# A change to a kernel

A Trainium2 kernel in raw Bass. Each change is traced through the code before it is run; then its result is given, and at the end why.

## The inputs

From the reference program:

~~~python
D_MODEL = 1024
BATCH = 1
SEQ = 512
DEPTH = 2
CHUNK = 64
N_MIXERS = 2
RWKV_HEAD = 64
RWKV_HEADS = D_MODEL // RWKV_HEAD
DECAY_LORA = 64
AAA_LORA = 64
MV_LORA = 32
GATE_LORA = 160
GN_EPS = 64e-5
CONV_WIDTH = 31
FFN_CONV_WIDTH = 3
D_FF = 2816
MEM_TOKENS = 256
XATTN_HEADS = 4
XATTN_HEAD_DIM = D_MODEL // XATTN_HEADS
NORM_EPS = 1e-6
LN_EPS = 1e-5
DEPTH_2 = 1
Q_BLOCK = 128
GLA_HEADS = 4
GLA_DK = 64
GLA_DV = 128
GLA_LOWRANK = 16
GLA_TAU = 16.0
FOX_HEADS = 8
FOX_HD = 64
CONV_W = 3
EPS = 1e-6
GLA_WIDTH = GLA_HEADS * GLA_DV
FOX_WIDTH = FOX_HEADS * FOX_HD
IN_SPLITS = (GLA_HEADS * GLA_DK, GLA_HEADS * GLA_DK, GLA_WIDTH, GLA_WIDTH, GLA_LOWRANK,
             FOX_WIDTH, FOX_WIDTH, FOX_WIDTH, FOX_HEADS, D_MODEL, D_MODEL)
IN_COLS = sum(IN_SPLITS)
IN_OFFSETS = tuple(int(v) for v in np.cumsum(IN_SPLITS)[:-1])
_drawn_inputs = setup_inputs
def setup_inputs(seed=0):
    out = dict(first_inputs(seed))
    for name, value in second_inputs(seed + 1).items():
        if name != "x":
            out[name + "_2"] = value
    return out
def setup_inputs(seed=0):
    import zlib
    import numpy as np
    out = dict(_drawn_inputs(seed))
    spreads = {}
    factors = {'mem_norm_g': 4.211,
     'norm_xattn_g': 6.365,
     'rwkv_w1': 2.908,
     'rwkv_w2': 2.832,
     'rwkv_ln_b': 3.326,
     'conv_b_in': 4.234,
     'conv_ln_b': 4.352,
     'conv_b_out': 2.736,
     'norm_mix_g_2': 3.566,
     'gla_alpha_b_2': 3.462,
     'gla_out_norm_g_2': 8.0,
     'fox_q_norm_g_2': 8.0,
     'fox_k_norm_g_2': 8.0,
     'gate_b_2': 3.801,
     'norm_ffn_g_2': 12.033,
     'conv_b_2': 16.646,
     'norm_final_g_2': 7.821}
    for name, (base, spread) in spreads.items():
        noise = np.random.default_rng([zlib.crc32(name.encode()), seed]).standard_normal(out[name].shape)
        drawn = base * np.exp(spread * noise) if base else spread * noise
        out[name] = __import__('jax').numpy.asarray(drawn.astype(out[name].dtype))
    for name, factor in factors.items():
        out[name] = (out[name] * factor).astype(out[name].dtype)
    return out
~~~

## The kernel

This version passes the check below. Parts that the changes do not touch are left out, as marked.

~~~python
from contextlib import ExitStack
import numpy as np
import concourse.bass as bass
from concourse import mybir
F32 = mybir.dt.float32
F32R = mybir.dt.float32r
ALU = mybir.AluOpType
ACT = mybir.ActivationFunctionType
AX = mybir.AxisListType
P = 128
D = 1024
KT = D // P
T = 512
MEM = 256
# ... lines 15 to 23 left out
ODD = 2
# ... lines 25 to 44 left out
MIXES = "kwagrv"
# ... lines 46 to 69 left out
    core = [(ss // 16 == tt // 16) & (ss < tt),
            (ss // 16 == tt // 16) & (tt < ss),
            (ss // 32 == tt // 32) & (ss // 16 != tt // 16) & (tt < ss),
            (ss // 32 != tt // 32) & (tt < ss),
            ss < tt, ss <= tt, ss == tt]
# ... lines 75 to 98 left out
class Chain:
    def __init__(self, eng, sem):
        self.eng, self.sem, self.base, self.n, self.at = eng, sem, 0, 0, None
# ... lines 102 to 104 left out
    def wait(self, back=0):
        v = self.base + self.n - back
        self.eng.wait_ge(self.sem, v if self.at is None else self.at + v)
    def enter(self, i, stride):
        self.base, self.n, self.at = self.base + self.n, 0, i * stride
    def leave(self, rounds, stride):
        assert self.n == stride, (self.n, stride)
        self.base, self.n, self.at = self.base + stride * rounds, 0, None
class Placed:
    def __init__(self, first, count, others):
        self.first, self.count, self.others = first, count, others
    def __getitem__(self, key):
        return (self.first if key[1] < self.count else self.others)[key]
class Plan:
    def __init__(self):
        self.total, self.first = {}, {}
# ... lines 121 to 129 left out
def build_program(nc, dram):
# ... lines 131 to 150 left out
            plan.take("kv1", tile=12)
            plan.take("kv1b", tile=4)
# ... lines 153 to 155 left out
            plan.take("kv0", tile=16)
# ... lines 157 to 179 left out
    with ctx:
        cursor = [2048]
        def size(shape):
            return 4 * int(np.prod(shape[1:]))
        def at(name, shape, dtype, offset):
            assert offset + size(shape) <= nc.sbuf_usable_end, (name, offset)
            return nc.alloc_sbuf_tensor_at(name, shape, dtype, offset=offset)
        def place(name, shape, dtype=F32):
            t = at(name, shape, dtype, cursor[0])
            cursor[0] += (size(shape) + 31) // 32 * 32
            return t
# ... lines 191 to 195 left out
        xt_at = cursor[0]
        xt = place("xt", [P, KT, T + 1])
        act_at = cursor[0]
        act_odd = place("act_odd", [P, KT, T], F32R)
        cursor[0] += 16384 + 256
        uph, upl = (at("up" + n, [P, KT, T], F32R, act_at + 160 + 16384 * j) for j, n in enumerate("hl"))
        acth, actl = Placed(act_odd, ODD, uph), upl
# ... lines 203 to 205 left out
        omu = at("omu", [P, 7 * KT], F32, 229120)
        tmp_at = cursor[0]
        tmp = place("tmp", [P, 2, T])
        sq_at = cursor[0]
        sq = place("sq", [P, 2, T])
        rstd_at = cursor[0]
        rstd = place("rstd", [P, T])
        zone = cursor[0]
# ... lines 214 to 221 left out
        cursor[0] = zone
        seqs = place("seqs", [P, 5, 16, 4, CH])
        seq = {n: seqs[:, j] for j, n in enumerate("wakrv")}
        v_at = cursor[0] - 16384
        yx_at = cursor[0]
        mixl = {0: place("mixl", [P, KT, T], F32R), 1: actl, 2: at("mixl_a", [P, KT, T], F32R, zone + 16384)}
        mixh = {0: at("mixh", [P, KT, T], F32R, v_at), 1: acth, 2: at("mixh_w", [P, KT, T], F32R, zone)}
        MIX_TO = {"k": 1, "w": 2, "a": 0, "g": 2, "r": 0, "v": 1}
        bsel = at("bsel", [P, 4, P], F32, rstd_at)
        gmidh = place("gmidh", [P, 2, T], F32R)
        gmidl = place("gmidl", [P, 2, T], F32R)
        mid_at = cursor[0]
        bonus = place("bonus", [8, 2, T])
        midh, midl = at("midh", [P, T], F32R, mid_at), at("midl", [P, T], F32R, mid_at + 2048)
        mid_all, gmid_all = at("mid_all", [P, T], F32, mid_at + 2048), at("gmid_all", [P, 2, T], F32, mid_at - 4096)
        plast = place("plast", [P, 16, 4])
        selk = place("selk", [P, 4, 8])
        kk, cs = (at("prep_" + n, [P, 4, T], F32, xt_at + 8192 * j) for j, n in enumerate(("kk", "cs")))
# ... lines 240 to 243 left out
        def core(name, shape):
            r = next(r for r in room if r[0] + size(shape) <= r[1])
            r[0] += size(shape)
            return at("core_" + name, shape, F32, r[0] - size(shape))
# ... lines 248 to 251 left out
        ND, AN0, CC, AT, TF, XX, UU, SS, VS = (both(n, 4) for n in ("nd", "an", "cc", "at", "tf", "x", "u", "s", "vs"))
        T1M, TBZ, WRE = both("t1m", 3, 4), both("tbz", 3, 4), both("wre", 4, 3)
        AN_NEXT, AN, BE, KTV, WA, WR, AK = (both(n, 2, 4) for n in ("an_next", "an12", "be", "ktv", "wa", "wr", "ak"))
        c_post = at("c_post", [P, 5, P], F32, yx_at)
        grs = at("grs", [P, KT, T], F32, zone + 16384)
        bselr = at("bselr", [8, 4, P], F32R, yx_at + 14336)
        bonus_h, bonus_l = (at("bonus_" + n, [8, 2, T], F32R, zone + 8192 + 4096 * j) for j, n in enumerate("hl"))
        cursor[0] = zone
        keys = place("keys", [P, KT, MEM])
        vals = place("vals", [P, KT, MEM])
        vtok = place("vtok", [P, 2, D])
        cursor[0] += 4096
# ... lines 264 to 270 stand in the diff
        assert cursor[0] == yx_at
        cursor[0] = yx_at + 2048
        meml = place("meml", [P, KT, MEM], F32R)
        meml_end = cursor[0]
        headh = Placed(at("head_odd", [P, KT, T], F32R, meml_end + 352), ODD,
                       at("headh", [P, KT, T], F32R, meml_end + 512))
        headl = at("headl", [P, KT, T], F32R, zone + 32768)
        cursor[0] = zone
        hidh, hidl = place("hidh", [P, FT, T], F32R), place("hidl", [P, FT, T], F32R)
        cu_at = cursor[0]
        cu = place("cu", [P, 4, T + 2])
        firsth, firstl = (at("first" + n, [P, KT, T], F32R, zone + 49504 + 16384 * j) for j, n in enumerate("hl"))
        assert act_at % 512 == 32 and zone % 512 == 192
        cg, cv, sg = (place("ffn_" + n, [P, 2, T]) for n in ("cg", "cv", "sg"))
        acc_y, acc_x = (at("acc_" + n, [P, T], F32, cu_at + 8256 + 2048 * j) for j, n in enumerate("yx"))
        cursor[0] = zone + 49152
        ub = place("ub", [P, KT, T])
        glu = place("glu", [P, KT, T])
        cursor[0] = meml_end
        gp = place("gp", [P, KT, T + CONVW - 1])
        diag = [place("diag1", [P, PETAPS, P])]
        cursor[0] = zone + 24576
        cursor[0] += 4096
        diag.insert(0, place("diag0", [P, PETAPS, P]))
        assert cursor[0] <= zone + 32768
        cursor[0] = zone
# ... lines 297 to 303 left out
        ket_at = cursor[0]
        ket = place("ket", [P, 4, 256])
        hyb_at = cursor[0]
# ... lines 307 to 310 left out
        assert cursor[0] <= 229120
        over = zone + 8192
        ls, le = at("ls", [P, 3, T], F32, over), at("le", [P, 3, T], F32, over + 6144)
        eb = at("eb", [P, 2, T], F32, over + 12288)
        enb = at("enb", [P, 2, T], F32, over + 6144)
        sct = at("sct", [P, 2, T], F32, over)
        states = at("gla_states", [P, NCH - 1, 2, P], F32, over + 4096)
        frs = at("frs", [P, 2, T], F32, over + 12288)
        fp = at("fox_p", [P, 2, 10 * P], F32, zone)
        fpt = at("fox_pt", [P, 2, 10 * P], F32, zone + 10240)
        yh, yl = at("yh", [P, KT, T], F32R, zone), at("yl", [P, KT, T], F32R, zone + 16384)
        gmask = hyb[:, T:T + P]
        hybr = at("hybr", [P, CONST_COLS["c_hybrid"]], F32R, hyb_at)
        ident_r, fmask_r = hybr[:, 0:P], hybr[:, T + P:T + 2 * P]
        cumh, cuml = (at("cum" + n, [P, T], F32R, ket_at + 2048 * j) for j, n in enumerate("hl"))
# ... lines 326 to 335 left out
        def key_square(j):
            return sq[:, j, :] if j < 2 else tmp[:, j - 2, :] if j < 4 else kk[:, j - 4, :]
# ... lines 338 to 349 left out
        val_ready, hi_ready, lo_ready = sem("val_ready"), sem("hi_ready"), sem("lo_ready")
# ... lines 351 to 361 left out
        mean_pe, var_pe, post_v, post_sq, post_ln, post_a, post_y, bonus_pe, bonus_split = (
            sem(n) for n in ("mean_pe", "var_pe", "post_v", "post_sq", "post_ln", "post_a", "post_y", "bonus_pe", "bonus_split"))
# ... lines 364 to 366 left out
        mem_in, mem_out, mem_back = sem("mem_in"), sem("mem_out"), sem("mem_back")
# ... lines 368 to 407 left out
        def _(sp):
            for j in range(4):
                sp.dma_start(xt[:, 2 * j:2 * j + 2, 1:T + 1], dram["x"][:, 2 * j:2 * j + 2, :]).then_inc(x_in[j], 16)
            sp.dma_start(common[:, :], dram["c_common"]).then_inc(common_in, 16)
            sp.dma_start(par[:, 0:NPAR], dram["par"]).then_inc(par_in, 16)
            with sp.Fori(0, UNITS // SLOTS) as i:
                for s in range(SLOTS):
                    sp.wait_ge(split_done, i * SLOTS + s + 1)
                    sp.dma_start(raw[:, s, :], dram["weights"][i * SLOTS + s]).then_inc(raw_in[s], 16)
            for k in (0, 2, 4, 6):
                sp.wait_ge(x_ready, plan("down2", "x") + SC + KT + k + 2)
                sp.dma_start(dram["out"][:, k:k + 2, 0:HALF], xt[:, k:k + 2, 1:HALF + 1]).then_inc(out_in, 16)
            for k in (2, 6):
                sp.wait_ge(x_ready, plan("down2", "x") + SC + 2 * KT + 1 + k + 2)
                sp.dma_start(dram["out"][:, k:k + 2, HALF:T], xt[:, k:k + 2, HALF + 1:T + 1]).then_inc(out_in, 16)
# ... lines 423 to 463 left out
        def _(pe):
# ... lines 465 to 482 left out
            def part(stage, k):
                pe.wait_ge(lo_ready, plan(stage, "split") + k + 1 + SC)
            def dense(stage, source, hi, lo, n=T, units=None, skip=0, also=None):
                u0, t0 = UNIT0[stage] + skip, plan(stage, "tile") + skip
                with pe.Fori(0, (units or dict(STREAM)[stage]) // SLOTS) as i:
                    for s in range(SLOTS):
                        split_unit(i * SLOTS + (u0 + s))
                        free_bank(i * SLOTS + (t0 + s))
                        for k in range(KT):
                            if s == 0:
                                part(source, k)
                            mm = product(bank[(t0 + s) % 4][:, 0:n], (u0 + s) % SLOTS, k,
                                         hi[:, k, 0:n], lo[:, k, 0:n], k == 0, k == KT - 1, rest=rest_at(hi, k))
                        mm.then_inc(units_used, 1)
                        if also:
                            also(i, s)
            def apart(t):
                pe.transpose(bank[t % 4][:, 0:P], ident, ident)
            def tile(stage, j, source, hi, lo, n=T, behind_plain=False):
                u, t = UNIT0[stage] + j, plan(stage, "tile") + j
                split_unit(u)
                free_bank(t)
                if behind_plain:
                    apart(t)
                for k in range(KT):
                    part(source, k)
                    ins = product(bank[t % 4][:, 0:n], u % SLOTS, k, hi[:, k, 0:n], lo[:, k, 0:n],
                                  k == 0, k == KT - 1, rest=rest_at(hi, k))
                ins.then_inc(units_used, 1)
# ... lines 512 to 791 left out
            with pe.Fori(0, NCH - 2) as i:
# ... lines 793 to 839 left out
            for j in range(KT):
                tile("o", j, "post", acth, actl)
                if j == 1:
                    norm_total("norm_mem0", MEM)
            def values_by_token(l):
                for mt in range(2):
                    for c in range(2):
                        for j in range(4):
                            ins = pe.transpose(bank[4 + 2 * mt + c][:, j * P:(j + 1) * P],
                                               vals[:, 4 * c + j, mt * P:(mt + 1) * P], ident)
                        ins.then_inc(vt_mm, 1)
# ... lines 851 to 857 stand in the diff
            def attention(l):
                def scores(h):
                    for tt in range(4):
                        for k in range(2):
                            ins = pe.matmul(bank[4 + tt // 2][:, (tt % 2) * MEM:(tt % 2 + 1) * MEM],
                                            query[:, 2 * h + k, tt * P:(tt + 1) * P], keys[:, 2 * h + k, :],
                                            start=(k == 0), stop=(k == 1))
# ... lines 865 to 869 left out
                if l == 0:
                    dense("q0", "norm_x0", acth, actl, units=4)
# ... lines 872 to 878 left out
                else:
# ... lines 880 to 882 left out
                    tile("q1", 1, "norm_x1", headh, headl, behind_plain=True)
# ... lines 884 to 915 left out
                tile(f"xo{l}", 0, f"heads{l}", headh, headl, behind_plain=True)
                for j in range(1, KT):
                    tile(f"xo{l}", j, f"heads{l}", headh, headl)
            def ffn(l):
# ... lines 920 to 924 left out
                tile(up, 1, norm, firsth, firstl, behind_plain=True)
                tile(up, 2, norm, firsth, firstl)
                dense(up, norm, uph, upl, units=2 * FT - 4, skip=3)
# ... lines 928 to 930 left out
            def convolution():
# ... lines 932 to 946 left out
                norm_total("norm_conv")
                tile("cin", 1, "norm_conv", acth, actl, behind_plain=True)
                for j in range(2, 8):
                    tile("cin", j, "norm_conv", acth, actl)
                for k in range(2, 6):
                    taps(k)
                    for j in (4 + 2 * k, 5 + 2 * k):
# ... lines 954 to 965 stand in the diff
            def hybrid():
                t0 = plan("in2", "tile")
                tile("in2", 0, "norm_h", acth, actl)
                pe.wait_ge(acc_ready, 1)
                pe.matmul(bank[4][:, :], ones, acc_x[:, :], start=True, stop=True)
                pe.matmul(bank[5][:, :], ones, acc_y[:, :], start=True, stop=True).then_inc(sum_mm, 1)
                def inner(skip, n):
                    dense("in2", "norm_h", acth, actl, units=n, skip=skip)
                tile("in2", 1, "norm_h", acth, actl, behind_plain=True)
# ... lines 975 to 993 left out
                tile("in2", 17, "norm_h", acth, actl, behind_plain=True)
# ... lines 995 to 999 left out
                def chunk_kv(c):
                    if c >= 4:
                        pe.wait_ge(kv_ready, c - 3)
                    r = slice(64 * (c % 2), 64 * (c % 2) + 64)
# ... lines 1004 to 1012 left out
                def gla_scores(h):
                    r, p = slice(64 * (h % 2), 64 * (h % 2) + 64), h // 2
                    if h >= 2:
                        pe.wait_ge(gla_scale, h - 1)
                    for tt in range(4):
                        t_ = slice(tt * P, (tt + 1) * P)
                        ins = pe.matmul(bank[4 + h % 2][:, t_], gqk[r, 2 + p, t_], gqk[r, p, t_], start=True, stop=True)
                    ins.then_inc(gs_mm, 1)
                def gla_head(h):
                    r, p = slice(64 * (h % 2), 64 * (h % 2) + 64), h // 2
# ... lines 1023 to 1138 left out
            def last_down():
                u0, t0 = UNIT0["down2"], plan("down2", "tile")
                for m in range(KT - 1):
                    free_bank(t0 + m)
                    for k in range(FT):
# ... lines 1144 to 1146 left out
                        if m == 0:
                            part("up2", k)
# ... lines 1149 to 1152 left out
                for h in range(2):
                    n = slice(h * HALF, (h + 1) * HALF)
# ... lines 1155 to 1184 left out
        def _(act):
            act.sem_inc(evacuated, UC)
            chain = Chain(act, act_chain)
            def hold():
                act.sem_inc(act_held, 1)
            def weight_high(u, i=None, per=SLOTS):
# ... lines 1191 to 1198 left out
                else:
                    act.wait_ge(units_used, i * per + (u + 1))
                    act.wait_ge(raw_in[s], i * (16 * (per // SLOTS)) + (16 * (u // SLOTS) + 16))
                    hold()
                act.activation(wh[:, s, :], raw[:, s, :], ACT.Identity).then_inc(split_hi, 1)
            def square(stage, source, n=T, ready=None):
                with act.Fori(0, KT // 2) as i:
                    for s in range(2):
# ... lines 1207 to 1209 left out
                        hold()
# ... lines 1211 to 1218 left out
            def mix_part(m):
# ... lines 1220 to 1222 left out
                if m >= 2:
                    act.wait_ge(val_ready, plan("mixk", "val") + m - 1)
                act.activation(mixed_part(m), x(k), ACT.Identity, scale=omu[:, c:c + 1]).then_inc(part_ready, 1)
            def mix_high(name, k0, k1):
                to = mixh[MIX_TO[name]]
                for k in range(k0, k1):
                    m = MIXES.index(name) * KT + k
                    act.wait_ge(val_ready, plan("mixk", "val") + m + 1)
                    act.activation(to[:, k, :], mixed_value(m), ACT.Identity).then_inc(hi_ready, 1)
                    if m + 2 < len(MIXES) * KT:
# ... lines 1233 to 1244 stand in the diff
                act.wait_ge(units_used, UNIT0[stage] + j + 1 + UC)
            def seq_tile(stage, i, name, j):
                used(stage, i)
                act.activation(seq[name][:, 8 * (j // 4):8 * (j // 4) + 8, j % 4, :],
                               bank_of(plan(stage, "tile") + i).rearrange("p (c t) -> p c t", t=CH),
                               ACT.Identity).then_inc(evacuated, 1)
# ... lines 1251 to 1256 left out
            def deltas(stage, skip=0, count=8):
                x0 = plan(stage, "x") + skip
                with act.Fori(0, count // 4) as i:
                    for s in range(4):
                        act.wait_ge(x_ready, i * 4 + (x0 + s + 1 + SC))
                        act.sem_inc(evacuated, 1)
                        weight_high(UNIT0[stage] + skip + s + SLOTS, i)
            def deltas_normed(stage, per, norm, gain=None, h=acth, again=None):
                x0, sq0 = plan(stage, "x"), plan(norm, "sq")
                g0, v0 = plan(norm, "split"), plan(norm, "val")
                n = 2 if gain else 1
                def half(i):
                    for s in range(4):
# ... lines 1270 to 1273 left out
                        act.wait_ge(val_ready, i * 4 + (v0 + s + 1))
                        hold()
                        act.activation(h[:, i * 4 + s, :], tmp[:, (g0 + s) % 2, :], ACT.Identity).then_inc(hi_ready, 1)
                        for j in range(n):
                            act.wait_ge(sq_used, i * (4 * n) + (sq0 + n * s + j + 1))
                            hold()
                            act.activation(sq[:, (n * s + j) % 2, :], x(i * 4 + s), ACT.Square,
                                           scale=pc(gain, i * 4 + s) if j else 1.0).then_inc(sq_ready, 1)
                        if again:
                            act.wait_ge(hi_ready, i * 4 + (g0 + s + 1))
                            hold()
# ... lines 1285 to 1287 left out
                if isinstance(h, Placed):
                    half(0)
                    half(1)
                else:
                    with act.Fori(0, 2) as i:
                        half(i)
            def last_deltas():
# ... lines 1295 to 1305 left out
                for h in range(2):
                    act.activation(tmp[:, 0, 0:1], b_eps, ACT.Ln)
                    n = slice(h * HALF, (h + 1) * HALF)
# ... lines 1309 to 1316 left out
            def total_rms(norm, n=T, to=rstd):
# ... lines 1318 to 1320 left out
                act.activation(to[:, 0:n], rstd[:, 0:n], ACT.Exp, scale=-0.5).then_inc(rstd_ready, 1)
# ... lines 1322 to 1325 left out
            act.activation(tmp[:, 0, 0:1], b_eps, ACT.Ln)
# ... lines 1327 to 1341 left out
            act.dma_start(selk[:, :, :], dram["c_prep"].rearrange("p (k h) -> p k h", k=4)).then_inc(selk_in, 16)
            act.dma_start(c_core[:, :, :], dram["c_core"].rearrange("p (k t) -> p k t", t=CH)).then_inc(ccore_in, 16)
            act.dma_start(bsel[:, :, :], dram["c_post"][:, 0:4 * P].rearrange("p (k m) -> p k m", k=4)).then_inc(bsel_in, 16)
# ... lines 1345 to 1409 left out
            def core_evac(g, to, b, c0, c1):
                src = psum.rearrange("p b t -> p (b t)")[:, (4 * g + b) * T + c0:(4 * g + b) * T + c1]
                act.activation(to, src.rearrange("p (j t) -> p j t", t=CH), ACT.Identity).then_inc(core_a[g], 1)
# ... lines 1413 to 1467 left out
            act.dma_start(c_post[:, :, :], dram["c_post"].rearrange("p (k m) -> p k m", k=5)).then_inc(cpost_in, 16)
# ... lines 1469 to 1474 left out
            act.dma_start(xt[:, :, 1:T + 1], dram["x"]).then_inc(xagain_in, 16)
            act.dma_start(mem[:, :, :], dram["mem"]).then_inc(mem_in, 16)
            g0, v0 = plan("post", "split"), plan("post", "val")
# ... lines 1478 to 1491 left out
            def post_high(k):
                act.wait_ge(val_ready, v0 + k + 1)
                act.activation(acth[:, k, :], tmp[:, (g0 + k) % 2, :], ACT.Identity).then_inc(hi_ready, 1)
# ... lines 1495 to 1524 left out
            for k in range(KT):
                squares("norm_mem0", k, mem[:, k, :])
            added_o(0)
            added_o(1)
            total_rms("norm_mem0", MEM)
            high_part("norm_mem0", memh, MEM)
# ... lines 1531 to 1538 left out
            def evac(stage, to, func=ACT.Identity, n=T, count=None, skip=0, bias=None):
                u0, t0 = UNIT0[stage] + skip, plan(stage, "tile") + skip
                with act.Fori(0, (count or dict(STREAM)[stage]) // 4) as i:
                    for s in range(4):
                        act.wait_ge(units_used, i * 4 + (u0 + s + 1 + UC))
                        hold()
                        act.activation(to(i * 4 + skip + s), bank_of(t0 + s)[:, 0:n], func).then_inc(evacuated, 1)
# ... lines 1546 to 1553 left out
            def memory_side():
                def kv_tile(j):
                    act.wait_ge(units_used, UNIT0["kv0"] + j + 1 + UC)
                    act.activation((keys if j < KT else vals)[:, j % KT, :], bank_of(plan("kv0", "tile") + j)[:, 0:MEM],
                                   ACT.Identity).then_inc(evacuated, 1)
                    weight_high(UNIT0["kv0"] + j + SLOTS)
                v0 = plan("norm_x0", "val")
                for j in range(4):
                    kv_tile(j)
                total_rms("norm_x0", to=bank[4])
                for j in range(4, 16):
                    kv_tile(j)
                    if j < 12:
                        act.wait_ge(val_ready, v0 + j - 3)
# ... lines 1568 to 1575 stand in the diff
                    act.wait_ge(smax_ready, 4 * l + h + 1)
                    for tt in range(4):
                        ins = act.activation(prob[:, h % 2, tt, :],
                                             bank[4 + tt // 2][:, (tt % 2) * MEM:(tt % 2 + 1) * MEM], ACT.Exp,
                                             bias=snegm[:, h, tt:tt + 1], scale=1.0 / 16,
                                             accum_out=ssum[:, h, tt:tt + 1])
                    ins.then_inc(p_exp, 1)
# ... lines 1583 to 1594 left out
                for h in range(4):
# ... lines 1596 to 1599 left out
                    for j in range(2 * h, 2 * h + 2):
# ... lines 1601 to 1603 left out
                        act.activation(tmp[:, (g0 + j) % 2, :], bank_of(t), ACT.Identity).then_inc(evacuated, 1)
                        act.wait_ge(evacuated, t + 1 + UC)
                        act.activation(headh[:, j, :], tmp[:, (g0 + j) % 2, :], ACT.Identity).then_inc(hi_ready, 1)
                deltas_normed(f"xo{l}", 1, f"norm_ffn{l}", h=uph, again=firsth)
            def ffn(l):
                total_rms(f"norm_ffn{l}")
                up, c0 = f"up{l}", plan(f"up{l}", "conv")
                g0, v0 = plan(up, "split"), plan(up, "val")
                per = 2 if l < 2 else 1
                with act.Fori(0, FT // 2) as i:
# ... lines 1614 to 1619 left out
                    for s in range(2):
                        act.wait_ge(val_ready, i * 2 + (v0 + s + 1))
                        hold()
                        act.activation(hidh[:, i * 2 + s, :], tmp[:, (g0 + s) % 2, :],
                                       ACT.Identity).then_inc(hi_ready, 1)
                if l == 1:
                    deltas_normed("down1", 3, "norm_h", "final_norm_g")
                elif l == 0:
                    deltas_normed("down0", 3, "norm_conv")
                else:
# ... lines 1630 to 1638 stand in the diff
                    act.activation(glu[:, k, :], glu[:, k, :], ACT.Sigmoid,
                                   bias=pc("conv_b_in", k + KT)).then_inc(sig_ready, 1)
                def weights(k):
                    weight_high(UNIT0["cin"] + 2 * k + SLOTS)
                    weight_high(UNIT0["cin"] + 2 * k + 1 + SLOTS)
                def diagonals(k):
                    if k >= 4:
# ... lines 1646 to 1653 left out
                def kv_tile(stage, j, to):
                    act.wait_ge(units_used, UNIT0[stage] + j + 1 + UC)
                    act.activation(to, bank_of(plan(stage, "tile") + j)[:, 0:MEM], ACT.Identity).then_inc(evacuated, 1)
# ... lines 1657 to 1660 left out
                act.activation(tmp[:, 0, 0:1], b_eps, ACT.Sigmoid)
# ... lines 1662 to 1685 left out
                for j in range(12):
                    kv_tile("kv1", j, (keys if j < KT else vals)[:, j % KT, :])
                    weight_high(UNIT0["kv1"] + j + SLOTS)
# ... lines 1689 to 1692 left out
                act.activation(tmp[:, 0, 0:1], b_eps, ACT.Ln)
                for j in range(3):
                    ln_square(2 * j)
                    ln_square(2 * j + 1)
                    kv_tile("kv1b", j, vals[:, 4 + j, :])
                ln_square(6)
                ln_square(7)
                weight_high(UNIT0["kv1b"] + SLOTS)
                kv_tile("kv1b", 3, vals[:, 7, :])
                weight_high(UNIT0["kv1b"] + 1 + SLOTS)
# ... lines 1703 to 1707 left out
                for k in range(KT):
                    act.wait_ge(lo_ready, g0 + k + 1)
                    act.wait_ge(uc_ready, KT + k + 1)
                    chain.step(act.activation(tmp[:, (g0 + k) % 2, :], ub[:, k, :], ACT.Silu, bias=pc("conv_ln_b", k)))
                    chain.wait()
                    act.activation(acth[:, k, :], tmp[:, (g0 + k) % 2, :], ACT.Identity).then_inc(hi_ready, 1)
                for j in range(2, 4):
                    weight_high(UNIT0["kv1b"] + j + SLOTS)
# ... lines 1716 to 1718 left out
            def hybrid():
                act.wait_ge(x_ready, plan("down1", "x") + KT + SC)
                act.dma_start(hyb[:, :], dram["c_hybrid"]).then_inc(hyb_in, 16)
                act.dma_start(w2g[:, :], dram["w2g"]).then_inc(hyb_in, 16)
# ... lines 1723 to 1838 left out
                for h in range(4):
                    act.activation(acth[:, h, :], gr[:, h, :], ACT.Identity).then_inc(hi_ready, 1)
                fox_exps(1)
                g0 = plan("fox", "split")
                for h in range(8):
# ... lines 1844 to 1853 left out
                    r, p = slice(64 * (h % 2), 64 * (h % 2) + 64), h // 2
                    act.wait_ge(fo_mm, h + 1)
                    act.wait_ge(lo_ready, g0 + p + 1)
                    act.activation(tmp[r, (g0 + p) % 2, :], bank[3 + 4 * (h % 2)][r, :],
                                   ACT.Identity).then_inc(fo_a, 1)
                    if h % 2:
                        act.wait_ge(fo_a, h + 1)
                        act.activation(acth[:, 4 + p, :], tmp[:, (g0 + p) % 2, :], ACT.Identity).then_inc(hi_ready, 1)
                g0, v0 = plan("branch", "split"), plan("branch", "val")
                for k in range(KT):
                    act.wait_ge(val_ready, v0 + k + 1)
                    act.activation(yh[:, k, :], tmp[:, (g0 + k) % 2, :], ACT.Identity).then_inc(hi_ready, 1)
# ... lines 1866 to 1869 left out
            def last_norm():
                for k in (0, 4):
                    act.wait_ge(x_ready, plan("down2", "x") + SC + 2 * KT + 1 + k + 2)
                    act.dma_start(dram["out"][:, k:k + 2, HALF:T], xt[:, k:k + 2, HALF + 1:T + 1]).then_inc(out_in, 16)
# ... lines 1874 to 1884 left out
        def _(dve):
# ... lines 1886 to 1891 left out
            def bank_of(t):
                return bank[t % 4]
            def lows(stage, h, l, i, n=T):
                g = plan(stage, "split")
                for s in range(2):
                    dve.wait_ge(hi_ready, i * 2 + (g + s + 1))
                    dve.tensor_tensor(l[:, i * 2 + s, 0:n], tmp[:, (g + s) % 2, 0:n],
# ... lines 1899 to 1905 stand in the diff
                            out=tmp[:, (plan(stage, "split") + s) % 2, 0:n], in0=source(i * 2 + s),
                            scalar=gain(i * 2 + s), in1=rstd[:, 0:n], op0=mul, op1=mul).then_inc(val_ready, 1)
                    lows(stage, h or acth, l or actl, i, n)
            def added(stage, per, skip, i, s, bias=None):
                xk = xt[:, i * 4 + (skip + s), 1:T + 1]
                dve.wait_ge(units_used, i * (4 * per) + (UNIT0[stage] + (skip + s + 1) * per + UC))
                b = bank_of(plan(stage, "tile") + skip + s)
# ... lines 1913 to 1917 left out
            def residual(stage, skip=0, count=KT):
                with dve.Fori(0, count // 4) as i:
                    for s in range(4):
                        added(stage, 1, skip, i, s)
            def residual_normed(stage, per, norm, gain, acc, col=0, h=acth, l=actl, bias=None, again=None):
# ... lines 1923 to 1926 left out
                def half(i):
                    for s in range(4):
                        k = i * 4 + s
                        xk, t_ = xt[:, k, 1:T + 1], tmp[:, (g0 + s) % 2, :]
# ... lines 1931 to 1933 left out
                        dve.tensor_scalar(t_, xk, pc(gain[0], k + col), pc(gain[1], k) if n == 2 else None,
                                          mul, mul if n == 2 else ALU.bypass).then_inc(val_ready, 1)
                        dve.wait_ge(hi_ready, i * 4 + (g0 + s + 1))
                        dve.tensor_tensor(l[:, k, :], t_, h[:, k, :].bitcast(F32), sub).then_inc(lo_ready, 1)
                        for j, b in enumerate(acc):
# ... lines 1939 to 1944 left out
                if isinstance(h, Placed):
                    half(0)
                    half(1)
                else:
                    with dve.Fori(0, 2) as i:
                        half(i)
            def residual_last():
# ... lines 1952 to 1959 left out
                for h in range(2):
                    n = slice(h * HALF, (h + 1) * HALF)
# ... lines 1962 to 1970 left out
            for j, v in enumerate((EPS, LN_EPS, GN_EPS, 10 * LN2, -3 * LN2, EPS ** 2)):
# ... lines 1972 to 1986 left out
            def mix_value(m):
# ... lines 1988 to 1990 left out
                dve.scalar_tensor_tensor(out=mixed_value(m), in0=xt[:, k, 0:T], scalar=pc("mu", k + MU[name] * KT),
                                         in1=mixed_part(m), op0=mul, op1=add).then_inc(val_ready, 1)
            def mix_low(m):
                to, k = MIX_TO[MIXES[m // KT]], m % KT
                dve.wait_ge(hi_ready, plan("mixk", "split") + m + 1)
# ... lines 1996 to 2092 left out
            def core_add(g, b, half, to, other):
                dve.tensor_tensor(to, quarter(bank[4 * g + b], half), other, add).then_inc(core_v[g], 1)
# ... lines 2095 to 2177 left out
            def post_value(n):
# ... lines 2179 to 2191 left out
                dve.scalar_tensor_tensor(out=chunks(tmp[:, (g0 + n) % 2, :]), in0=v_, scalar=pc("ln_b", n),
                                         in1=chunks(bank_of(plan("g2", "tile") + n)), op0=add, op1=mul).then_inc(val_ready, 1)
            def post_low(k):
                dve.wait_ge(hi_ready, g0 + k + 1)
                dve.sem_inc(evacuated, 1)
                dve.tensor_tensor(actl[:, k, :], tmp[:, (g0 + k) % 2, :], acth[:, k, :].bitcast(F32), sub).then_inc(lo_ready, 1)
# ... lines 2198 to 2209 left out
            chain.step(dve.memset(rstd[:, 0:MEM], 0.0))
            chain.wait()
            for k in range(KT):
                squares_added("norm_mem0", k, MEM)
            for j in range(2):
                added("o", 1, j, 0, 0)
            normed("norm_mem0", lambda k: mem[:, k, :], lambda k: pc("mem_norm_g", k), memh, meml, MEM)
# ... lines 2217 to 2225 left out
            def attention(l):
                if l == 0:
                    s0 = plan("norm_x0", "split")
                    def stream_low(k):
                        dve.wait_ge(hi_ready, s0 + k + 1)
                        dve.tensor_tensor(actl[:, k, :], stream_value(k), acth[:, k, :].bitcast(F32), sub).then_inc(lo_ready, 1)
                    dve.wait_ge(rstd_ready, plan("norm_x0", "rstd") + 1)
                    for k in range(KT):
                        dve.wait_ge(lo_ready, s0 + k + 1)
                        dve.scalar_tensor_tensor(out=stream_value(k), in0=x(k), scalar=pc("norm_xattn_g", k),
                                                 in1=bank[4], op0=mul, op1=mul).then_inc(val_ready, 1)
# ... lines 2237 to 2246 left out
                def soft_max(h):
                    dve.wait_ge(sc_mm, 4 * l + h + 1)
                    chain.step(dve.tensor_reduce(smax[:, h, :], psum[:, 4:6, :].rearrange(
                        "p b (a m) -> p (b a) m", m=MEM), AX.X, ALU.max))
                    chain.wait()
                    dve.tensor_scalar(snegm[:, h, :], smax[:, h, :], -1.0 / 16, None, mul).then_inc(smax_ready, 1)
                def head_lows(h):
                    for j in range(2 * h, 2 * h + 2):
                        dve.wait_ge(hi_ready, g0 + j + 1)
                        dve.tensor_tensor(headl[:, j, :], tmp[:, (g0 + j) % 2, :], headh[:, j, :].bitcast(F32),
# ... lines 2257 to 2262 left out
                def weights_of(h):
                    dve.wait_ge(p_exp, 4 * l + h + 1)
                    chain.step(dve.reciprocal(srec[:, h, :], ssum[:, h, :]))
                    chain.wait()
                    dve.tensor_tensor(prob[:, h % 2, :, :], prob[:, h % 2, :, :],
                                      srec[:, h, :].rearrange("p (a o) -> p a o", o=1).to_broadcast([P, 4, MEM]),
                                      mul).then_inc(p_ready, 1)
                soft_max(1)
                if l:
# ... lines 2272 to 2278 stand in the diff
                    dve.tensor_copy(probt[:, h % 2, 0, :], bank[6]).then_inc(pt_v, 1)
                    if h < 3:
                        weights_of(h + 1)
                    if h < 2:
                        soft_max(h + 2)
                    if h:
# ... lines 2285 to 2287 left out
            def ffn(l):
# ... lines 2289 to 2291 left out
                g0, v0 = plan(f"up{l}", "split"), plan(f"up{l}", "val")
                dve.wait_ge(rstd_ready, plan(f"norm_ffn{l}", "rstd") + 1)
                def scaled(i, s):
# ... lines 2295 to 2297 left out
                    else:
                        dve.wait_ge(val_ready, i * 2 + (v0 - 1 + s // 2))
# ... lines 2300 to 2303 left out
                with dve.Fori(0, FT // 2) as i:
                    chain.enter(i, 8)
                    for s in range(4):
                        col = (i * 2 + s // 2) * 3 + ((s % 2) * FT * 3 + l * 2 * FT * 3)
                        to = (cv if s % 2 else cg)[:, s // 2, :]
                        scaled(i, s)
                        dve.wait_ge(evacuated, i * 4 + (t0 + s + 1 + UC))
                        chain.step(dve.tensor_scalar(to, cu[:, s, 2:T + 2], pc("ffn_dw", col + 2), None, mul))
                    for s in range(4):
                        col = (i * 2 + s // 2) * 3 + ((s % 2) * FT * 3 + l * 2 * FT * 3)
                        to = (cv if s % 2 else cg)[:, s // 2, :]
                        chain.wait(3)
                        chain.step(dve.scalar_tensor_tensor(out=to, in0=cu[:, s, 1:T + 1], scalar=pc("ffn_dw", col + 1),
                                                            in1=to, op0=mul, op1=add))
                    for s in range(4):
                        col = (i * 2 + s // 2) * 3 + ((s % 2) * FT * 3 + l * 2 * FT * 3)
                        to = (cv if s % 2 else cg)[:, s // 2, :]
                        chain.wait(3 - s)
                        dve.scalar_tensor_tensor(out=to, in0=cu[:, s, 0:T], scalar=pc("ffn_dw", col),
                                                 in1=to, op0=mul, op1=add).then_inc(conv_ready, 1)
                    for s in range(2):
# ... lines 2325 to 2327 left out
                        dve.tensor_tensor(tmp[:, (g0 + s) % 2, :], sg[:, s, :], cv[:, s, :], mul).then_inc(val_ready, 1)
# ... lines 2329 to 2337 left out
            def convolution():
# ... lines 2339 to 2342 left out
                def evac(k):
                    for j, to in ((2 * k, gp[:, k, CONVW - 1:]), (2 * k + 1, glu[:, k, :])):
                        dve.wait_ge(units_used, UNIT0["cin"] + j + 1 + UC)
                        dve.tensor_tensor(to, bank_of(t0 + j), rstd[:, :], mul).then_inc(evacuated, 1)
# ... lines 2347 to 2440 left out
                def low(k):
                    dve.wait_ge(hi_ready, g0 + k + 1)
# ... lines 2443 to 2454 left out
            def hybrid():
                t0, u0 = plan("in2", "tile"), UNIT0["in2"]
                dve.wait_ge(rstd_ready, plan("norm_h", "rstd") + 1)
                def scaled(to, j):
                    dve.wait_ge(units_used, u0 + j + 1 + UC)
                    dve.tensor_tensor(to, bank_of(t0 + j), rstd[:, :], mul).then_inc(evacuated, 1)
# ... lines 2461 to 2553 left out
                def fox_lows(p):
                    dve.wait_ge(hi_ready, g0 + p + 1)
# ... lines 2556 to 2569 left out
                for h in range(4):
                    dve.wait_ge(hi_ready, plan("gla", "split") + h + 1)
# ... lines 2572 to 2587 left out
                with dve.Fori(0, KT // 2) as i:
                    for s in range(2):
# ... lines 2590 to 2597 left out
                        dve.tensor_tensor(tmp[:, (g0 + s) % 2, :], ga, gb, add).then_inc(val_ready, 1)
                    lows("branch", yh, yl, i)
                residual_normed("out2", 1, "norm_ffn2", ["norm_ffn_g_2"], [rstd], 0, uph, upl, again=firstl)
            def ffn2(scaled):
                t0, v0, g0 = plan("up2", "tile"), plan("up2", "val"), plan("up2", "split")
                with dve.Fori(0, FT // 2) as i:
# ... lines 2604 to 2621 left out
                    for s in range(2):
# ... lines 2623 to 2625 left out
                        dve.tensor_tensor(tmp[:, (g0 + s) % 2, :], sg[:, s, :], cu[:, 2 * s + 1, 2:T + 2],
                                          mul).then_inc(val_ready, 1)
# ... lines 2628 to 2716 left out
def kernel(**inputs):
# ... lines 2718 to 2721 left out
    dram = {n[3:]: nc.dram_tensor(n, a.shape, F32, kind="ExternalInput").ap() for n, a in arrays.items()}
    dram["out"] = nc.dram_tensor("out_x", (P, KT, T), F32, kind="ExternalOutput").ap()
    dram["memn"] = nc.dram_tensor("memn", (2, P, KT, MEM), F32, kind="Internal").ap()
# ... lines 2725 to 2728 left out
~~~

## The check

Each version is built for the chip and then run in the instruction-level simulator with its race detector on. The run must end, and the outputs must be finite and agree with the reference within bounds. A version can fail by a data race, a semaphore race, a deadlock, NaN or inf, wrong values, a read of memory that it has not written, or a refusal by the build. The simulator fills memory that was never written with NaN and refuses most reads of bytes that still belong to an earlier tile. The race detector takes semaphore waits and drains, with what follows from them, as order. Queue order serves between TensorE's matmuls and transposes, except in the row-tile case below; on another engine it does not order a compute instruction's write after an earlier compute instruction's read, whatever the distance. It also counts as data races, when nothing orders them, two engines on one PSUM bank and 32-partition quadrant, reads included; two matmuls from different row tiles of one tiling mode into one bank and quadrant; and two Pool instructions in which different Q7 cores both read or both write the same 16 partitions, the cores being counted from each operand's start partition. A wait on an engine's compute instruction covers its earlier compute instructions. Most reads of SBUF or PSUM bytes last written under another tensor's name are refused, padding included.

## Change 1, to the kernel above

~~~diff
--- before.py
+++ after.py
@@ -264,7 +264,7 @@
         smax, snegm, ssum, srec = (place("soft_" + n, [P, 4, 4]) for n in ("max", "negm", "sum", "rec"))
         cursor[0] = zone + 32768
         mem = place("mem", [P, KT, MEM])
-        memh = place("memh", [P, KT, MEM], F32R)
+        memh = Placed(at("mem_odd", [P, ODD, MEM], F32R, zone + 24576 + 352), ODD, place("memh", [P, KT, MEM], F32R))
         query = place("query", [P, KT, T])
         prob = place("prob", [P, 2, 4, MEM])
         probt = place("probt", [P, 2, 2, T])
@@ -851,7 +851,10 @@
             def memory_side():
                 dense("kv0", "norm_mem0", memh, meml, n=MEM, units=4)
                 norm_total("norm_x0")
-                dense("kv0", "norm_mem0", memh, meml, n=MEM, units=12, skip=4)
+                tile("kv0", 4, "norm_mem0", memh, meml, n=MEM, behind_plain=True)
+                dense("kv0", "norm_mem0", memh, meml, n=MEM, units=8, skip=5)
+                for j in range(13, 16):
+                    tile("kv0", j, "norm_mem0", memh, meml, n=MEM)
                 pe.wait_ge(lo_ready, plan("norm_x0", "split") + KT + SC)
                 pe.wait_ge(evacuated, plan("kv0", "tile") + 16 + UC)
                 values_by_token(0)
@@ -954,12 +957,15 @@
                         tile("cin", j, "norm_conv", acth, actl)
                 taps(6)
                 taps(7)
-                pe.wait_ge(mem_back, 32)
-                dense("kv1", "norm_mem0", memh, meml, n=MEM)
+                pe.wait_ge(mem_back, 48)
+                tile("kv1", 0, "norm_mem0", memh, meml, n=MEM, behind_plain=True)
+                dense("kv1", "norm_mem0", memh, meml, n=MEM, units=8, skip=1)
+                for j in range(9, 12):
+                    tile("kv1", j, "norm_mem0", memh, meml, n=MEM)
                 mean(0, 6)
                 mean(6, KT).then_inc(mean_mm, 1)
                 for j in range(4):
-                    tile("kv1b", j, "norm_mem0", memh, meml, n=MEM)
+                    tile("kv1b", j, "norm_mem0", memh, meml, n=MEM, behind_plain=j == 0)
                 norm_total("ln")
                 dense("cout", "ln", acth, actl)
                 values_by_token(1)
@@ -1233,12 +1239,10 @@
                         mix_part(m + 2)
             def high_part(stage, to, n=T, count=KT):
                 g0, v0 = plan(stage, "split"), plan(stage, "val")
-                with act.Fori(0, count // 2) as i:
-                    for s in range(2):
-                        act.wait_ge(val_ready, i * 2 + (v0 + s + 1))
-                        hold()
-                        act.activation(to[:, i * 2 + s, 0:n], tmp[:, (g0 + s) % 2, 0:n],
-                                       ACT.Identity).then_inc(hi_ready, 1)
+                for k in range(count):
+                    act.wait_ge(val_ready, v0 + k + 1)
+                    hold()
+                    act.activation(to[:, k, 0:n], tmp[:, (g0 + k) % 2, 0:n], ACT.Identity).then_inc(hi_ready, 1)
             def bank_of(t):
                 return bank[t % 4]
             def used(stage, j=0):
@@ -1568,8 +1572,10 @@
                         act.activation(acth[:, j - 4, :], stream_value(j - 4), ACT.Identity).then_inc(hi_ready, 1)
                     if j == 4:
                         act.wait_ge(lo_ready, plan("norm_mem0", "split") + KT + SC)
-                        for part, kept in enumerate((memh, meml)):
-                            act.dma_start(dram["memn"][part], kept[:, :, :].bitcast(F32)).then_inc(mem_out, 16)
+                        for part, kept, b in ((0, memh.first, slice(0, ODD)), (0, memh.others, slice(ODD, KT)),
+                                              (1, meml, slice(0, KT))):
+                            act.dma_start(dram["memn"][part][:, b, :],
+                                          kept[:, b, :].bitcast(F32)).then_inc(mem_out, 16)
                 values_by_token(0)
             def attention(l):
                 def exps(h):
@@ -1630,9 +1636,10 @@
                     last_deltas()
             def convolution():
                 act.wait_ge(x_ready, plan("down0", "x") + KT + SC)
-                act.wait_ge(mem_out, 32)
-                for part, kept in enumerate((memh, meml)):
-                    act.dma_start(kept[:, :, :].bitcast(F32), dram["memn"][part]).then_inc(mem_back, 16)
+                act.wait_ge(mem_out, 48)
+                for part, kept, b in ((0, memh.first, slice(0, ODD)), (0, memh.others, slice(ODD, KT)),
+                                      (1, meml, slice(0, KT))):
+                    act.dma_start(kept[:, b, :].bitcast(F32), dram["memn"][part][:, b, :]).then_inc(mem_back, 16)
                 total_rms("norm_conv")
                 def sigmoid(k):
                     act.wait_ge(evacuated, plan("cin", "tile") + 2 * k + 2 + UC)
@@ -1899,7 +1906,7 @@
                                       h[:, i * 2 + s, 0:n].bitcast(F32), sub).then_inc(lo_ready, 1)
             def normed(stage, source, gain, h=None, l=None, n=T):
                 dve.wait_ge(rstd_ready, plan(stage, "rstd") + 1)
-                with dve.Fori(0, KT // 2) as i:
+                for i in range(KT // 2):
                     for s in range(2):
                         dve.wait_ge(lo_ready, i * 2 + (plan(stage, "split") + s + 1))
                         dve.scalar_tensor_tensor(
@@ -2272,7 +2279,7 @@
                     queries(7, 8)
                 weights_of(0)
                 if l == 0:
-                    dve.wait_ge(mem_out, 32)
+                    dve.wait_ge(mem_out, 48)
                 g0 = plan(f"heads{l}", "split")
                 for h in range(4):
                     dve.wait_ge(pt_mm, 4 * l + h + 1)
~~~

### Trace

1. Hunks in diff order.
 - Placement: `memh` becomes a `Placed`. Planes 0 and 1 go to `mem_odd` at `zone + 24576 + 352`, the others stay at the old address.
 - PE `memory_side`: kv0's 12-unit dense becomes tile 4, dense of 8 with skip 5, and tiles 13 to 15.
 - PE `convolution`: the wait on `mem_back` becomes 48. kv1 becomes tile 0, dense of 8 with skip 1, and tiles 9 to 11. kv1b tile 0 gains a transpose.
 - ACT `high_part`: the device loop becomes a Python loop.
 - ACT stores to `memn`: two DMAs become three, on `mem_out`.
 - ACT reloads: two become three, on `mem_back`, behind `mem_out` 48.
 - DVE `normed`: the device loop becomes a Python loop.
 - DVE `attention`: the wait on `mem_out` becomes 48.

2. Bytes, relative to zone. `keys` is 8*256*4 = 8192, so 0..8192. `vals` is 8192..16384 and `vtok` (2*1024*4) is 16384..24576. The skip of 4096 ends at 28672, and the four soft tensors take 64 bytes each from there. `mem_odd` has 2*256*4 = 2048 bytes, so 24928..26976, wholly inside the skipped gap. `mem` is 32768..40960. `place("memh", ...)` still runs, giving 40960..49152, then `query` to 65536, `prob` to 73728 and `probt` to 81920. The cursor is unchanged, so `assert cursor[0] == yx_at` answers as before. Alignment: zone % 512 = 192, so `mem_odd` starts at 32 mod 512 like `act_odd`, and the others stay at 192 mod 512.

3. Does another live tensor use 24928..26976 at the first write? `seqs` covers it, and so does `grs` (16384..32768). The first write is ACT's `act.activation(to[:, k, 0:n], ...)` behind `val_ready, v0 + k + 1` of norm_mem0. DVE produces that in `normed`, which comes after its post work in its stream. A wait on an engine's compute instruction covers its earlier compute instructions, so DVE's accesses to `grs` are ordered. PE's total for norm_mem0 stands after o tiles 0 and 1, and tile 0 waits all eight "post" parts. ACT's total waits that result, so earlier PE reads are ordered too. ACT's own post writes feed DVE's post values. The exact lines using `grs` are left out. The printed chain closes the question for accesses by these engines before norm_mem0.

4. Do later tensors overwrite planes 0 and 1 too soon? In attention 0, `headl` is 32768..49152, away from `mem_odd`. The first printed writer over it is `hidh` (22 planes of 2048 bytes, from zone). ACT writes `hidh` behind DVE's `val_ready`, and DVE has by then passed `dve.wait_ge(mem_out, 48)`, which covers all three stores. PE's kv0 reads precede its attention matmuls, whose results DVE waited on. Ordered.

5. Conv reload. ACT waits `x_ready` for all of down0, which follows PE's last reads of `hidh`, then `mem_out` 48. Three loads follow: planes 0 and 1 into `mem_odd`, 2 to 7 into `memh`, 0 to 7 into `meml`. In this phase `diag0` starts at 24576 + 4096 = 28672, above 26976. `ub` starts at 49152, `glu` follows, and `vtok` ends at 24576. Nothing printed crosses `mem_odd`. PE reads only after `mem_back` 48, so the bytes were last written under the name `mem_odd`.

6. Counts. Each DMA adds 16, so three give 48. The Trainium skill's DMA page warns that an intermediate value on a shared semaphore says nothing about which bytes landed. Here each wait is for the full total, so it means all three. Printed waits on `mem_out` are ACT's and DVE's, on `mem_back` PE's; all became 48. Any further wait would be in omitted lines.

7. DMA shapes. `memh.first[:, 0:2, :]` is [128, 2, 256] and `dram["memn"][0][:, 0:2, :]` matches. `memh.others[:, 2:8, :]` is [128, 6, 256], as is its DRAM slice. `meml` takes all eight. Both sides are F32 after `bitcast`, so no cast on ACT's queue. The store waits `lo_ready` for eight norm_mem0 lows; DVE waited `hi_ready` before each, so ACT's writes are complete.

8. Can `Placed` take every index? `key[1] < self.count` needs a Python integer. `high_part` now passes k = 0..7: k = 0 and 1 select `mem_odd`, 2 and 7 the others. `lows` reads `h[:, i * 2 + s, 0:n]` with i now an integer. `dense` and `tile` index by Python k. `h or acth` keeps a `Placed`, which defines no length or truth method. No printed whole-tensor slice of `memh` remains: the DMAs go through `.first` and `.others`.

9. Does unrolling change the handshake? Old trip i, s waited `i*2 + v0 + s + 1`; new k = 2i + s waits `v0 + k + 1`. At k = 0 that is v0+1, at k = 5 v0+6, at k = 7 v0+8. The buffer `(g0 + k) % 2` equals `(g0 + s) % 2` since 2i is even. Eight `hold()` increments remain eight. DVE's `normed` keeps waits and increments with i from 0 to 3. Any other caller would get the same sequence.

10. PE kv0. Units 0..3, then 4, then 5..12, then 13..15: sixteen. The skipped dense has u0 = UNIT0+5 and t0 = plan+5. Trip 0 does units 5..8 and trip 1 units 9..12, with slots `(u0 + s) % SLOTS` repeating every four. SLOTS itself is left out, but two trips of four fit the other uses (`count // 4`, `units=4`). Each unit still increments `units_used` once, so ACT's `kv_tile(j)` waits still match. ACT refills with `weight_high(... + j + SLOTS)` in the same order.

11. PE kv1: 0, then 1..4 and 5..8, then 9..11: twelve, matching `plan.take("kv1", tile=12)`. kv1b has four, as before. `part` repeats waits on values already reached, so it cannot hold PE.

12. Could `apart` collide or spoil sums? `pe.transpose(bank[t % 4][:, 0:P], ident, ident)` follows `free_bank(t)`, so the bank's earlier tile is out. For kv0 tile 4 the bank is that of tile 0, whose copy-out ACT signals by `evacuated` before its later waits. The transpose is fp32 to fp32 PSUM, 128 by 128. The product starts with `k == 0`; the PSUM page says `first_mm` clears the bits of the bank and overwrites, so identity values do not survive in the columns written. PE writes to one bank are in program order, over full rows. ACT waits on the last matmul's `units_used`, which covers the transpose.

13. Deadlock check: kv0 tile 4 needs tile 0's copy-out, which ACT does in `kv_tile(0)` before `total_rms("norm_x0")`. That total needs PE's `norm_total`, issued before tile 4. kv1 tile 0 needs `mem_back`, issued early in ACT's `convolution`. No cycle shows.

14. Weighing: no fault was found in printed lines. The riskiest new access is ACT's write of `mem_odd` over bytes of `grs`, closed by `act.wait_ge(val_ready, v0 + k + 1)`. The remainder is unseen users of the gap. The version is expected to pass.

Verdict before the run: it passes the check (chance of passing: 85 in 100).

### Result

The version passed the check. It also gave the right result on a Trainium2 chip.

## Why change 1 passed

A near version failed with a data race:

~~~text
RaceCondition: Single-core race (core 0)
WRITE(grs_119) without proper synchronization with prior op WRITE(mem_130) that updates mem_in to 16, but this WRITE only waited on mem_in >= 0. The prior op is SDMA packets on HWDGE queue of Activation (qActDynamicHW) engines 0,1,2,3,4,5,6,7,8,9,10,11,12,13,14,15 (#5 on engine 0).
Prior Instruction I-15978 : ACT DMACopy out=[dt.float32@mem_130_set:[[2048, 128], [1, 2048]]] in=[dt.float32@in_mem_set:[[2048, 128], [1, 2048]]] queue=qActDynamicHW mode=Copy oob_is_err=True cce_op=AluOpType.bypass single_packet=False ant_dge_precooked=True  update:S[mem_in]+=16
[cut]
~~~

From that version to this one:

~~~diff
--- before.py
+++ after.py
@@ -263,9 +263,7 @@
         cursor[0] += 4096
         smax, snegm, ssum, srec = (place("soft_" + n, [P, 4, 4]) for n in ("max", "negm", "sum", "rec"))
-        cursor[0] = zone + 32256
+        cursor[0] = zone + 32768
         mem = place("mem", [P, KT, MEM])
-        memh = Placed(at("mem_odd", [P, KT, MEM], F32R, cursor[0] + 352), ODD,
-                      at("memh", [P, KT, MEM], F32R, cursor[0] + 512))
-        cursor[0] += 512 + 8192
+        memh = Placed(at("mem_odd", [P, ODD, MEM], F32R, zone + 24576 + 352), ODD, place("memh", [P, KT, MEM], F32R))
         query = place("query", [P, KT, T])
         prob = place("prob", [P, 2, 4, MEM])
~~~

The easiest place to break is the room around `mem`. ACT issues `act.dma_start(mem[:, :, :], dram["mem"])` before the post values it waits for, and waits on `mem_in` only after it has written `grs`, so its bytes must be clear of `grs`.

Counted from `zone`, `grs` is 8*512*4 = 16384 bytes at 16384, ending at 32768. The passing version keeps `cursor[0] = zone + 32768`, so `mem` is 32768..40960 and only touches that end.

The near version started `mem` at `zone + 32256` to make room for a full-size `mem_odd`. Its 8192 bytes then ended at 40448, and 32256..32768 lay in both tensors: 512 bytes, the last 128 columns of plane 7 of `grs`. The message names that pair, `WRITE(grs_119)` against the DMA `WRITE(mem_130)`, with the later write having waited only on `mem_in >= 0`.

The new `mem_odd` is only `[P, ODD, MEM]`, 2048 bytes at 24928..26976 inside the 4096-byte skip. It does lie under `grs`, but it is written late, by ACT behind `act.wait_ge(val_ready, v0 + k + 1)` of norm_mem0, not by an early DMA. The rule comes from the message and the Trainium skill's DMA page: a later access is ordered behind a DMA's write by a wait on the DMA's completion semaphore.

The trace in hindsight. The forecast was right. Steps 2 and 3 decided it: the first put `mem` at 32768..40960, and the second put `grs` at 16384..32768 and closed `mem_odd` by ACT's `val_ready` wait. The trace never set those two ranges side by side or noted that `grs` is written after the `mem` load is issued and before anything waits on `mem_in`, which is the fault the near version met; its riskiest access was `mem_odd` over `grs` instead. Step 3 rested on left-out lines for the accesses to `grs`, and step 10 on the left-out value of SLOTS. The pass settles both doubts for this version, as well as the unseen users of the gap.

To carry over. When a change makes room for a new buffer in a reused arena, compare each buffer filled by an early DMA, in bytes, with the tensors still live at that issue or used before its completion is waited for, and put the new buffer in a gap whose first write is already ordered behind them.
